# A change to a kernel

A Trainium2 kernel in raw Bass. Each change is traced through the code before it is run; then its result is given, and at the end why.

## The inputs

From the reference program:

~~~python
D_MODEL = 1024
BATCH = 1
SEQ = 1024
DEPTH = 1
CTX_LEN = 256
GRID_W = 64
D_MIX = D_MODEL
D_LRU = D_MIX // 2
LRU_BLOCKS = 8
LRU_BLOCK_W = D_LRU // LRU_BLOCKS
CONV_W = 4
LRU_C = 8.0
GLA_HEADS = 4
D_GLA_V = D_MIX - D_LRU
D_GLA_K = D_GLA_V // 2
GLA_DK = D_GLA_K // GLA_HEADS
GLA_DV = D_GLA_V // GLA_HEADS
GATE_RANK = 16
GATE_TAU = 16.0
GLA_CHUNK = 64
N_EXPERTS = 32
TOP_K = 4
D_EXPERT = D_MODEL
SWIGLU_LIMIT = 7.0
SWIGLU_ALPHA = 1.702
MOE_BLOCK = 128
N_MOD = 6
DEEPNORM_ALPHA = (2.0 * DEPTH) ** 0.25
DEEPNORM_BETA = (8.0 * DEPTH) ** -0.25
LN_EPS = 1e-5
RMS_EPS = 1e-6
SPLIT_SIZES = (D_LRU, D_LRU, D_GLA_K, D_GLA_K, D_GLA_V, D_GLA_V, GATE_RANK)
D_IN = sum(SPLIT_SIZES)
SPLIT_POINTS = tuple(sum(SPLIT_SIZES[:i + 1]) for i in range(len(SPLIT_SIZES) - 1))
kernel_name = "hymba_rglru_gla_moe_dit_layer"
f32 = jnp.float32
~~~

The reference program's inputs, by name, type and shape:

~~~text
x: float32 [1, 1024, 1024]
c: float32 [1, 1024]
ctx: float32 [1, 256, 1024]
c_ctx: float32 [1024]
w_ada: float32 [1, 1024, 6144]
b_ada: float32 [1, 6144]
w_in: float32 [1, 1024, 2576]
conv_w: float32 [1, 4, 512]
conv_b: float32 [1, 512]
lru_wa: float32 [1, 2, 8, 64, 64]
lru_ba: float32 [1, 2, 512]
lru_wx: float32 [1, 2, 8, 64, 64]
lru_bx: float32 [1, 2, 512]
lru_lam: float32 [1, 2, 512]
gla_wa: float32 [1, 2, 16, 256]
gla_ba: float32 [1, 2, 256]
gla_norm_g: float32 [1, 512]
w_out: float32 [1, 1024, 1024]
ln1_g: float32 [1, 1024]
ln1_b: float32 [1, 1024]
w_router: float32 [1, 1024, 32]
b_router: float32 [1, 32]
w_gate: float32 [1, 32, 1024, 1024]
b_gate: float32 [1, 32, 1024]
w_up: float32 [1, 32, 1024, 1024]
b_up: float32 [1, 32, 1024]
w_down: float32 [1, 32, 1024, 1024]
b_down: float32 [1, 32, 1024]
ln2_g: float32 [1, 1024]
ln2_b: float32 [1, 1024]
~~~

## The kernel

This version passes the check below. Parts that the changes do not touch are left out, as marked.

~~~python
import math
from contextlib import ExitStack
import concourse.bass as bass
from concourse import mybir
ALU = mybir.AluOpType
ACT = mybir.ActivationFunctionType
AX_X = mybir.AxisListType.X
F32 = mybir.dt.float32
I32 = mybir.dt.int32
U32 = mybir.dt.uint32
P = 128
BANK = 512
# ... lines 13 to 15 left out
        self.eng, self.sem, self.n = eng, sem, 0
    def link(self, ins):
        self.n += 1
        ins.then_inc(self.sem, 1)
        self.eng.wait_ge(self.sem, self.n)
def layer(nc, x, c, ctx, c_ctx, w_ada, b_ada, w_in, conv_w, conv_b, lru_wa, lru_ba, lru_wx, lru_bx,
          lru_lam, gla_wa, gla_ba, gla_norm_g, w_out, ln1_g, ln1_b, w_router, b_router, w_gate,
          b_gate, w_up, b_up, w_down, b_down, ln2_g, ln2_b, out):
    SEQ, D = x.shape[1], x.shape[2]
# ... lines 25 to 28 left out
    KD = D // P
    NT, NTC = SEQ // P, CTX // P
    D_LRU = conv_w.shape[2]
    JL = D_LRU // P
    DK, DV = 64, 128
# ... lines 34 to 38 left out
    NE, TOPK = w_router.shape[2], 4
# ... lines 40 to 42 left out
    HT, QR = 64, 32
    QW = D // 4
    MAXJ = NE - 1 + SEQ * TOPK // P
    OUTER, INNER = 16, 4
    assert OUTER * INNER >= MAXJ + 1
    JOBS = OUTER * INNER
    JW = JOBS + 4
    GUP, DNP = 8, 4
    NC = 8
    J_TYP, J_ORD, J_E, J_FIRST, J_LIVE, J_NJ, J_STORED, J_THREE = range(8)
    TROWS = OUTER * INNER + 4
    NOTOKEN = 1 << 20
# ... lines 55 to 60 left out
    with ctxs:
        def sb(name, shape, dt=F32):
            return ctxs.enter_context(nc.sbuf_tensor(name, shape, dt))
        def sem(name):
            return ctxs.enter_context(nc.semaphore(name))
        ident = sb("ident", [P, P])
# ... lines 67 to 70 left out
        ada1 = sb("ada1", [P, 2, KD, 2])
        adarow = sb("adarow", [P, 4, D])
# ... lines 73 to 75 left out
        small = sb("small", [P, 64])
        tab = sb("tab", [1, NC * TROWS], I32)
        C_C, C_CTX, C_BADA, C_CONVW, C_CONVB = 0, 8, 16, 32, 48
        C_BA, C_BX, C_LAM, C_GBA, C_GN, NPAR = 52, 60, 68, 76, 80, 84
        AW = 45056
        arena = sb("arena", [P, AW])
        def reg(off, *shape):
            n = 1
            for s in shape:
                n *= s
            assert off + n <= AW
            v = arena[:, off:off + n]
            if len(shape) == 2:
                v = v.rearrange("p (a b) -> p a b", a=shape[0])
            if len(shape) == 3:
                v = v.rearrange("p (a b c) -> p a b c", a=shape[0], b=shape[1])
            if len(shape) == 4:
                v = v.rearrange("p (a b c d) -> p a b c d", a=shape[0], b=shape[1], c=shape[2])
            return v
# ... lines 95 to 98 left out
        QT = reg(O_QT, PAIRS, SEQ)
        KT = reg(O_KT, PAIRS, L)
# ... lines 101 to 128 left out
        O_X1 = 24576
        X1 = reg(O_X1, NT, D)
# ... lines 131 to 133 left out
        h2b = reg(o, 2, D); o += 2048
        h2T = reg(o, KD, P); o += 1024
        ln1r = reg(o, 2, D); o += 2048
        wrt = reg(o, KD, NE); o += 256
# ... lines 138 to 140 left out
        OH = reg(o, NT, TOPK, NE); o += 1024
        Mx = reg(o, NT, NE); o += 256
        Mc = reg(o, NT, NE); o += 256
        lgt = reg(o, NT, NE); o += 256
        mx8 = reg(o, NT, 8); o += 64
        ix8 = reg(o, NT, 8).bitcast(U32); o += 64
        ixf = reg(o, NT, 8); o += 64
# ... lines 148 to 154 stand in the diff
        pos, posi = reg(o, NT, TOPK), reg(o + 32, NT, TOPK).bitcast(I32); o += 64
# ... lines 156 to 162 stand in the diff
        topw = lw[:, 512:544].rearrange("p (t k) -> p t k", t=NT)
        id1 = lw[:, 544:576].rearrange("p (t k) -> p t k", t=NT)
        sidx, sidxq = lw[:, 612:613].bitcast(U32), lw[:, 614:615].bitcast(U32)
        wcol, wcolq = lw[:, 616:617], lw[:, 618:619]
        brt = lw[:, 640:672]
        ioti2 = lw[:, 672:704].bitcast(I32)
        tokid = lw[:, 704:736].bitcast(I32).rearrange("p (t k) -> p t k", t=NT)
        tok1 = lw[:, 736:737].bitcast(I32)
        iota_i = lw[:, 768:896].bitcast(I32)
        o = 1024
        rows2 = lw[:, o:o + 8 * JOBS].rearrange("p (h j a) -> p h j a", h=4, a=2); o += 8 * JOBS
        row_w = lw[:, 0:4 * JW].rearrange("p (h j) -> p h j", h=4)
        tok_f = lw[:, o:o + 4 * JW].bitcast(I32).rearrange("p (h j) -> p h j", h=4); o += 4 * JW
# ... lines 176 to 182 stand in the diff
        st, mv = small[:, 0:12], small[:, 12:14]
        ln_sum, ln_neg, ln_sq, ln_std, ln_r = (small[:, c:c + NT] for c in (16, 24, 40, 48, 56))
# ... lines 185 to 193 left out
        xT = reg(o, KD, P); o += 1024
        gb = reg(o, D); o += 1024
        ub = reg(o, D); o += 1024
        sg = reg(o, D); o += 1024
        aT = reg(o, KD, P); o += 1024
        yb = reg(o, D); o += 1024
# ... lines 200 to 206 stand in the diff
        psall = ctxs.enter_context(nc.psum_tensor("psall", [P, 8 * BANK], F32))
        ps = [psall[:, i * BANK:(i + 1) * BANK] for i in range(8)]
        psG, psU = psall[:, 0:2 * BANK], psall[:, 2 * BANK:4 * BANK]
        psT, psY = psall[:, 4 * BANK:6 * BANK], psall[:, 6 * BANK:8 * BANK]
        FULL = [(0, P, 0, 0, D)]
# ... lines 212 to 218 stand in the diff
        const_ready = sem("const_ready")
        d_par, d_lruw, d_bada, d_wv = sem("d_par"), sem("d_lruw"), sem("d_bada"), sem("d_wv")
# ... lines 221 to 226 left out
        ada_used, ada1_ready, adarow_done = sem("ada_used"), sem("ada1_ready"), sem("adarow_done")
# ... lines 228 to 241 left out
        d_wout, d_ln1 = sem("d_wout"), sem("d_ln1")
        d_xres = [sem("d_xres0"), sem("d_xres1")]
# ... lines 244 to 255 stand in the diff
        d_bias, d_bdn, bias_spread, bdn_spread = sem("d_bias"), sem("d_bdn"), sem("bias_spread"), sem("bdn_spread")
        gu_used, dn_used, gu_free = sem("gu_used"), sem("dn_used"), sem("gu_free")
# ... lines 258 to 262 left out
        gidx_ready, sidx_ready = sem("gidx_ready"), sem("sidx_ready")
# ... lines 264 to 267 left out
        JB = 5
# ... lines 269 to 278 left out
        for n, (kind, j, c0, w) in enumerate(tiles):
# ... lines 280 to 290 left out
        plan, at_job, at_ada, NADA = [("job", i) for i in range(3)], 3, 0, 16
# ... lines 292 to 343 left out
        def _(sp):
# ... lines 345 to 392 left out
            sp.dma_start(wv, win_v[:, :, CV:CV + BANK]).then_inc(d_wv, 16)
# ... lines 394 to 403 left out
            sp.wait_ge(gla_done, 32)
            sp.wait_ge(gla_done, 4)
# ... lines 406 to 415 stand in the diff
                    if u is not None:
                        sp.wait_ge(gu_used, GUP * u + (q + 1))
                    w_v = (w_gate, w_up)[q % 2][0].rearrange("e (q c p) n -> e q p c n", c=2, p=P)[:, q // 2]
                    sp.dma_start(ring[q], w_v[ds(e, 1)].rearrange("a p c n -> p (a c) n")).then_inc(d_gu[q], 16)
            for t in range(NT + 1):
# ... lines 421 to 423 left out
                if t < NT:
                    if t >= 2:
                        sp.wait_ge(x1_ready, t - 1)
                    if t:
                        sp.dma_start(xres[:, t % 2], x[0, t * P:(t + 1) * P, :]).then_inc(d_xres[t % 2], 16)
                if t >= 1:
                    sp.wait_ge(h2_ready, t)
                    sp.dma_start(h2_dram[(t - 1) * P:t * P, :], h2b[:, (t - 1) % 2]).then_inc(h2_stored[(t - 1) % 2], 16)
# ... lines 432 to 488 left out
        def gate_up(pe, kind, u, order_, k0, k1):
# ... lines 490 to 493 left out
            for sweep in sweeps:
                for k in range(k0, k1):
                    for g in range(2):
# ... lines 497 to 502 left out
                        if sweep == "full":
                            for s in range(2):
                                mm = pe.matmul(ps[2 * g + s], xT[:, k, :], w[:, s * BANK:(s + 1) * BANK],
# ... lines 506 to 512 stand in the diff
                            for j in range(4):
                                mm = pe.matmul(ps[2 * g + 1][QR * j:QR * j + QR, 0:QW], xT[:, k, r], w[:, j * QW:(j + 1) * QW],
                                               start=(k == 0), stop=(k == KD - 1), skip_group_check=True)
# ... lines 516 to 565 left out
        def turn(pe, src, n, first=0):
# ... lines 567 to 570 left out
        def _(pe):
# ... lines 572 to 745 left out
            def ranks(T):
                pe.wait_ge(sel_ready, T + 1)
                if T:
                    pe.matmul(ps[7][:, T * NE:(T + 1) * NE], ones[:, :], Mc[:, T - 1, :], start=True, stop=False,
                              skip_group_check=True)
                pe.matmul(ps[7][:, T * NE:(T + 1) * NE], tri[:, :], Mx[:, T, :], start=(T == 0), stop=True,
                          skip_group_check=True).then_inc(rank_mm, 1)
            def out_lru(t):
                if t >= 2:
                    pe.wait_ge(y_gated, 2 * (t - 1))
# ... lines 756 to 759 left out
            def out_gla(t):
                for s in range(2):
                    for k in range(JL, KD):
                        mm = pe.matmul(ps[2 * (t % 2) + s][:, :], YT[:, k, t * P:(t + 1) * P],
# ... lines 764 to 783 stand in the diff
                mm.then_inc(logit_mm, 1)
# ... lines 785 to 790 left out
            turn_outputs(1)
# ... lines 792 to 797 stand in the diff
                if t >= 1:
                    turn_rows(t - 1)
                if t + 2 < NT:
# ... lines 801 to 828 stand in the diff
                pe.alloc_register(f"pe_{n}") for n in ("typ_p", "ord_p", "typ_c", "ord_c", "typ_n", "ord_n", "wait_p", "wait_c"))
# ... lines 830 to 832 left out
            with pe.Fori(0, OUTER) as o4:
                with pe.If(typ_of(pe, typ_p) + typ_of(pe, typ_c) > 0):
                    with pe.Fori(0, INNER) as i4:
# ... lines 836 to 841 stand in the diff
                            by_kind(pe, tp, lambda kind: turn(pe, ub, JOB_KINDS[kind][2] // P, JOB_KINDS[kind][1] // P).then_inc(act_turned, 1))
                            pe.nop()
# ... lines 844 to 850 left out
        def _(act):
# ... lines 852 to 855 left out
            act.activation(small[:, 0:8], small[:, 0:8], ACT.Exp, scale=-1.0).then_inc(cs_ready, 1)
# ... lines 857 to 860 left out
            for n in range(0, 24, 2):
# ... lines 862 to 864 left out
                act.activation(uT_out(n), uT_in(n), ACT.Identity,
                               bias=ada1[:, 0, k, who:who + 1], scale=ada1[:, 1, k, who:who + 1]).then_inc(uT_act, 1)
# ... lines 867 to 996 left out
                scaled(1, T, 0).then_inc(on_act, 1)
# ... lines 998 to 1003 stand in the diff
                if T >= 2:
                    act.wait_ge(x_stored[T % 2], 16 * (T // 2))
# ... lines 1006 to 1016 stand in the diff
            act.wait_ge(tab_ready, 16)
# ... lines 1018 to 1020 left out
            with act.Fori(0, OUTER) as o4:
                with act.If(typ_of(act, typ_p) + typ_of(act, typ_c) > 0):
                    with act.Fori(0, INNER) as i4:
                        u = o4 * INNER + i4
                        with act.If(typ_of(act, typ_p) > 0):
                            act.wait_ge(act_turned, u + 1)
                            act.copy(aT[:, 0:4].rearrange("p k n -> p (k n)"), ps[4]).then_inc(aT_act, 1)
                        with act.If(typ_of(act, typ_c) > 0):
                            act.wait_ge(g_biased, u + 1)
                            act.activation(sg, gb, ACT.Sigmoid, scale=SWIGLU).then_inc(sg_ready, 1)
# ... lines 1031 to 1058 left out
        def _(dve):
# ... lines 1060 to 1299 left out
            dve.wait_ge(adarow_done, NADA + 1)
            nstat = [0]
            def stats(v):
# ... lines 1303 to 1305 left out
                dve.nop().then_inc(var_ready, 1)
                nstat[0] += 1
                dve.wait_ge(std_ready, nstat[0])
# ... lines 1309 to 1316 stand in the diff
                link(dve.tensor_tensor(OH[:, T], iot.unsqueeze(1).to_broadcast([P, TOPK, NE]),
                                       ixf[:, T, 0:TOPK].unsqueeze(2).to_broadcast([P, TOPK, NE]), ALU.is_equal))
                link(dve.tensor_reduce(Mx[:, T], OH[:, T].rearrange("p k e -> p e k"), AX_X, ALU.add))
                if T:
# ... lines 1321 to 1327 stand in the diff
                    dve.wait_ge(iota_ready, 3)
                    link(dve.tensor_copy(iot, ioti2))
# ... lines 1330 to 1335 stand in the diff
                    select(t - 2)
                for s in range(2):
                    q = slice(s * BANK, (s + 1) * BANK)
                    dve.wait_ge(out_mm, 2 * t + s + 1)
                    dve.tensor_tensor(yv[:, q], ps[2 * (t % 2) + s][:, :], adarow[:, 0, q], ALU.mult).then_inc(y_gated, 1)
                dve.wait_ge(y_gated, 2 * t + 2)
# ... lines 1342 to 1345 left out
                if t == 0:
                    dve.wait_ge(d_ln1, 32)
# ... lines 1348 to 1459 stand in the diff
                if kind > 1:
                    mm = dve.tensor_copy(wcol, row_w[:, 0 if kind == 4 else 1, ds(u, 1)])
# ... lines 1462 to 1464 left out
                dve.wait_ge(dn_used, u * DNP + DNP)
# ... lines 1466 to 1479 left out
            def swiglu(u, kind):
# ... lines 1481 to 1498 left out
                dve.wait_ge(sg_ready, u + 1)
# ... lines 1500 to 1514 stand in the diff
            dve.reg_mov(typ_p, 0)
# ... lines 1516 to 1563 left out
        def _(pool):
# ... lines 1565 to 1591 left out
            for t in range(NT):
                pool.wait_ge(x1_ready, t + 1)
                if t == 0:
                    pool.iota(tokid, pattern=[[P, NT], [0, TOPK]], base=0, channel_multiplier=1).then_inc(iota_ready, 1)
                    pool.iota(ioti2, pattern=[[1, NE]], base=0, channel_multiplier=0).then_inc(iota_ready, 1)
                    link(pool.iota(tok1, pattern=[[0, 1]], base=0, channel_multiplier=1))
                    pool.iota(iota_i, pattern=[[1, P]], base=0, channel_multiplier=0).then_inc(iota_ready, 1)
                if t >= 2:
                    pool.wait_ge(h2_stored[t % 2], 16 * (t // 2))
                    pool.wait_ge(h2_turned, 2 * (t - 1))
                link(pool.tensor_tensor(chunked(h2b[:, t % 2]), natural(X1[:, t]), natural(adarow[:, 2]), ALU.mult))
                pool.tensor_tensor(chunked(h2b[:, t % 2]), chunked(h2b[:, t % 2]), natural(adarow[:, 1]), ALU.add).then_inc(h2_ready, 1)
            for b in range(2):
                pool.wait_ge(h2_stored[b], 8 * NT)
            pool.wait_ge(h2_turned, 2 * NT)
            def gather(col, n, kind):
# ... lines 1608 to 1614 stand in the diff
            def scatter(u, kind):
# ... lines 1616 to 1627 left out
                if kind == 4:
                    add_rows(sidx, slice(0, D), 1).then_inc(y_stored, 16)
                if kind == 3:
                    done = pool.value_load(tab[0:1, ds(u * NC + J_THREE, 1)], min_val=16, max_val=16 * NE)
                    add_rows(sidxq, slice(BANK, BANK + QW), 4).then_inc(yq_stored, 16)
                    pool.wait_ge(yq_stored, done)
                    settle(pool)
                if kind in (2, 3):
                    add_rows(sidx, slice(0, BANK), 2).then_inc(y_stored, 16)
# ... lines 1637 to 1659 stand in the diff
                    with pool.Fori(0, INNER) as i4:
# ... lines 1661 to 1668 left out
                        with pool.If(tp > 0):
# ... lines 1670 to 1673 left out
                            pool.nop().then_inc(yb_free, 1)
# ... lines 1675 to 1715 left out
~~~

## The check

Each version is built for the chip and then run in the instruction-level simulator with its race detector on. The run must end, and the outputs must be finite and agree with the reference within bounds. A version can fail by a data race, a semaphore race, a deadlock, NaN or inf, wrong values, a read of memory that it has not written, or a refusal by the build. The simulator fills memory that was never written with NaN and refuses most reads of bytes that still belong to an earlier tile. The race detector takes semaphore waits and drains, with what follows from them, as order. Queue order serves between TensorE's matmuls and transposes, except in the row-tile case below; on another engine it does not order a compute instruction's write after an earlier compute instruction's read, whatever the distance. It also counts as data races, when nothing orders them, two engines on one PSUM bank and 32-partition quadrant, reads included; two matmuls from different row tiles of one tiling mode into one bank and quadrant; and two Pool instructions in which different Q7 cores both read or both write the same 16 partitions, the cores being counted from each operand's start partition. A wait on an engine's compute instruction covers its earlier compute instructions. Most reads of SBUF or PSUM bytes last written under another tensor's name are refused, padding included.

## Change 1, to the kernel above

~~~diff
--- before.py
+++ after.py
@@ -148,7 +148,7 @@
         ev = reg(o, NT, TOPK); o += 32
         iot = reg(o, NE); o += 32
         assert o <= AW
-        o = O_X1 + 8192 + 2048
+        o = 18432
         tmpO = reg(o, NT, TOPK, NE); o += 1024
         Gx = reg(o, NT, NE); o += 256
         rt = reg(o, 16, NE); o += 512
@@ -156,7 +156,15 @@
         slotf, jobf = reg(o, NT, TOPK), reg(o + 32, NT, TOPK); o += 64
         loi, hii = reg(o, NT, TOPK).bitcast(I32), reg(o + 32, NT, TOPK).bitcast(I32); o += 64
         empty = reg(o, 4, JOBS); o += 4 * JOBS
-        assert o <= O_X1 + 8192 + 6144
+        over = reg(o, NT, NE); o += 256
+        first_is = reg(o, NT, P); o += NT * P
+        spread4 = reg(o, P); o += P
+        quarter_of = reg(o, 4); o += 4
+        chunk0 = reg(o, 1); o += 1
+        rank0 = reg(o, NT); o += NT
+        first4 = reg(o, 4); o += 4
+        first_id = reg(o, 4); o += 4
+        assert o <= 24576
         slot_is = reg(O_X1, NT, TOPK, P)
         job_is = reg(O_X1 + 4096, NT, TOPK, JOBS, 2)
         lw = lruw[:, :, :].rearrange("p a b -> p (a b)")
@@ -176,7 +184,7 @@
         assert o <= 2048
         CW = D // 4
         tok_g = reg(O_X1 + 18432, 4, JW).bitcast(I32)
-        gidx = reg(O_X1 + 18432 + 4 * JW, 4).bitcast(U32)
+        gidx = lw[:, 1808:1812].bitcast(U32)
         slots = masks[:, 0, :].bitcast(F32)
         jobcol = masks[:, 1, 0:JOBS].bitcast(F32)
         tabc = small[:, 32:32 + NC].bitcast(I32)
@@ -200,7 +208,8 @@
         ebias = reg(o, 3, D); o += 3072
         assert o <= AW
         xacc = reg(16384, 2, D)
-        brow = reg(O_X1, 3 * D)[0:1, :]
+        brow = adarow[0:1, 0:3, :].rearrange("p a b -> p (a b)")
+        mod2 = ada1[:, :, :, :].rearrange("p a b c -> p (a b c)")[:, 0:2 * KD].rearrange("p (s k) -> p s k", s=2)
         fin = reg(0, NT, D)
         ln2r = reg(8192, 2, D)
         lnx = reg(10240, 2, D)
@@ -212,7 +221,7 @@
         HALF = [(HT * j, HT * j + HT, 0, BANK * j, BANK) for j in range(2)]
         QUARTER = [(QR * j, QR * j + QR, BANK, QW * j, QW) for j in range(4)]
         JOB_KINDS = {4: (FULL, 0, D), 3: (HALF + QUARTER, 0, BANK + QW), 2: (HALF, 0, BANK), 1: (QUARTER, BANK, BANK + QW)}
-        QUARTER_AT = {1: P - QR, 3: HT - QR}
+        QUARTER_AT = {1: 0, 3: HT}
         settled = sem("settled")
         var_ready, std_ready = sem("var_ready"), sem("std_ready")
         vch, ach, pch = sem("vector_chain"), sem("scalar_chain"), sem("pool_chain")
@@ -244,12 +253,12 @@
         out_mm, y_gated, x1_ready, h2_ready, h2_stored, h2_turned, h2T_ready, logit_mm = (
             sem("out_mm"), sem("y_gated"), sem("x1_ready"), sem("h2_ready"), [sem("h2_stored0"), sem("h2_stored1")],
             sem("h2_turned"), sem("h2T_ready"), sem("logit_mm"))
-        d_rt, sel_ready, rank_mm, lgt_read = sem("d_rt"), sem("sel_ready"), sem("rank_mm"), sem("lgt_read")
+        d_rt, sel_ready, rank_mm = sem("d_rt"), sem("sel_ready"), sem("rank_mm")
         list_in, list_mm, list_ready, half_mm = sem("list_in"), sem("list_mm"), sem("list_ready"), sem("half_mm")
         x_scaled, x_stored = sem("x_scaled"), [sem("x_stored0"), sem("x_stored1")]
         iota_ready, top_exp_in, top_exp, tab_stored, tab_ready = (
             sem("iota_ready"), sem("top_exp_in"), sem("top_exp"), sem("tab_stored"), sem("tab_ready"))
-        tab_col, moe_clear = sem("tab_col"), sem("moe_clear")
+        tab_col, moe_clear, mod_turned = sem("tab_col"), sem("moe_clear"), sem("mod_turned")
         y_biased, w_now = sem("y_biased"), sem("w_now")
         d_gu = [sem(f"d_gu{q}") for q in range(GUP)]
         d_dn = [sem(f"d_dn{q}") for q in range(DNP)]
@@ -406,10 +415,7 @@
             sp.dma_start(xres[:, 0], x[0, 0:P, :]).then_inc(d_xres[0], 16)
             for i, v in enumerate((ln1_g, ln1_b)):
                 sp.dma_start(ln1r[:, i], v.partition_broadcast(P).rearrange("p a n -> p (a n)")).then_inc(d_ln1, 16)
-            for j in range(4):
-                for b in range(2):
-                    sp.dma_start(wrt[32 * j:32 * j + 32].rearrange("p (a b) e -> p b a e", a=4)[:, b],
-                                 w_router[0].rearrange("(b j a i) e -> b j i a e", j=4, a=4, i=32)[b, j]).then_inc(d_rt, 16)
+            sp.dma_start(wrt, w_router[0].rearrange("(k p) e -> p k e", p=P)).then_inc(d_rt, 16)
             sp.dma_start(brt, b_router.partition_broadcast(P).rearrange("p a n -> p (a n)")).then_inc(d_rt, 16)
             def gu_pieces(e, u):
                 for q in range(GUP):
@@ -506,7 +512,7 @@
                                                start=(k == 0), stop=(k == KD - 1))
                         if sweep == "half":
                             for j in range(2):
-                                mm = pe.matmul(ps[2 * g][HT * j:HT * j + HT, :], xT[:, k, HT:P], w[:, j * BANK:(j + 1) * BANK],
+                                mm = pe.matmul(ps[2 * g][HT * j:HT * j + HT, :], xT[:, k, 0:HT], w[:, j * BANK:(j + 1) * BANK],
                                                start=(k == 0), stop=(k == KD - 1), skip_group_check=True)
                         if sweep == "quarter":
                             r = slice(QUARTER_AT[kind], QUARTER_AT[kind] + QR)
@@ -764,20 +770,24 @@
                                        wout[:, k, s * BANK:(s + 1) * BANK], start=False, stop=(k == KD - 1))
                     mm.then_inc(out_mm, 1)
             def turn_rows(T):
-                pe.wait_ge(h2_ready, T + 1)
+                pe.wait_ge(x1_ready, T + 1)
                 if T >= 1:
                     pe.wait_ge(h2T_ready, 2 * T)
                 for k in range(KD):
                     mm = pe.transpose(ps[4 + k // 4][:, (k % 4) * P:(k % 4 + 1) * P],
-                                      h2b[:, T % 2, k * P:(k + 1) * P], ident[:, :])
+                                      X1[:, T, k * P:(k + 1) * P], ident[:, :])
                     if k % 4 == 3:
                         mm.then_inc(h2_turned, 1)
+            def first_rows(T):
+                pe.wait_ge(list_in, T + 1)
+                pe.matmul(ps[6][:, 2 * NE:2 * NE + TOPK], first_is[:, T, :], id1[:, T, :], start=(T == 0), stop=(T == NT - 1),
+                          skip_group_check=True).then_inc(list_mm, 1)
             def logits(T):
                 if T == 0:
-                    pe.wait_ge(d_rt, 144)
+                    pe.wait_ge(d_rt, 32)
                 pe.wait_ge(h2T_ready, 2 * T + 2)
                 if T >= 1:
-                    pe.wait_ge(lgt_read, T)
+                    pe.wait_ge(sel_ready, T)
                 for k in range(KD):
                     mm = pe.matmul(ps[6][:, 0:NE], h2T[:, k, :], wrt[:, k, :],
                                    start=(k == 0), stop=(k == KD - 1))
@@ -792,6 +802,11 @@
             out_lru(1)
             pe.wait_ge(gla_done, 32)
             pe.wait_ge(gla_done, 4)
+            pe.wait_ge(adarow_done, NADA + 1)
+            for q in range(2 * KD):
+                mm = pe.transpose(ps[6][:, 2 * NE + 2 * q:2 * NE + 2 * q + 2],
+                                  adarow[0:2, 1 + q // KD, (q % KD) * P:(q % KD + 1) * P], ident[0:2, 0:2])
+            mm.then_inc(mod_turned, 1)
             for t in range(NT + 1):
                 if t < NT:
                     out_gla(t)
@@ -801,28 +816,36 @@
                     out_lru(t + 2)
                 if t >= 1:
                     logits(t - 1)
+            for T in range(NT - 2):
+                first_rows(T)
             ranks(NT - 1)
             pe.matmul(ps[7][:, NT * NE:(NT + 1) * NE], ones[:, :], Mc[:, NT - 1, :], start=True, stop=True,
                       skip_group_check=True).then_inc(rank_mm, 1)
-            for T in range(NT):
-                pe.wait_ge(list_in, T + 1)
-                for k in range(TOPK):
-                    mm = pe.matmul(ps[0][:, 0:2 * JOBS], slot_is[:, T, k, :],
-                                   job_is[:, T, k, :, :].rearrange("p j a -> p (j a)"),
-                                   start=(T == 0 and k == 0), stop=(T == NT - 1 and k == TOPK - 1))
-            mm.then_inc(list_mm, 1)
+            first_rows(NT - 2)
+            first_rows(NT - 1)
             pe.wait_ge(list_ready, 1)
-            for t in range(4):
-                for p0, p1, _, _, _ in QUARTER:
-                    mm = pe.matmul(ps[1][p0:p1, 2 * JOBS * t:2 * JOBS * (t + 1)], ident[:, QR * t:QR * (t + 1)],
+            pe.matmul(ps[6][:, 2 * NE + TOPK:2 * NE + 2 * TOPK], spread4, first4, start=True, stop=True,
+                      skip_group_check=True).then_inc(list_mm, 1)
+            def job_lists():
+                for T in range(NT):
+                    pe.wait_ge(list_in, NT + T + 1)
+                    for k in range(TOPK):
+                        mm = pe.matmul(ps[4][:, 0:2 * JOBS], slot_is[:, T, k, :],
+                                       job_is[:, T, k, :, :].rearrange("p j a -> p (j a)"),
+                                       start=(T == 0 and k == 0), stop=(T == NT - 1 and k == TOPK - 1))
+                mm.then_inc(list_mm, 1)
+                pe.wait_ge(list_ready, 2)
+                for t in range(4):
+                    for p0, p1, _, _, _ in QUARTER:
+                        mm = pe.matmul(ps[5][p0:p1, 2 * JOBS * t:2 * JOBS * (t + 1)], ident[:, QR * t:QR * (t + 1)],
+                                       rows2[:, 0, :, :].rearrange("p j a -> p (j a)"), start=True, stop=True,
+                                       skip_group_check=True)
+                mm.then_inc(half_mm, 1)
+                for p0, p1, _, _, _ in HALF:
+                    mm = pe.matmul(ps[6][p0:p1, 0:2 * JOBS], ident[:, 0:HT],
                                    rows2[:, 0, :, :].rearrange("p j a -> p (j a)"), start=True, stop=True,
                                    skip_group_check=True)
-            mm.then_inc(half_mm, 1)
-            for p0, p1, _, _, _ in HALF:
-                mm = pe.matmul(ps[2][p0:p1, 0:2 * JOBS], ident[:, HT:P],
-                               rows2[:, 0, :, :].rearrange("p j a -> p (j a)"), start=True, stop=True,
-                               skip_group_check=True)
-            mm.then_inc(half_mm, 1)
+                mm.then_inc(half_mm, 1)
             pe.nop().then_inc(act_turned, 1)
             pe.wait_ge(tab_ready, 16)
             typ_p, ord_p, typ_c, ord_c, typ_n, ord_n, wait_p, wait_c = (
@@ -836,6 +859,8 @@
                         u = o4 * INNER + i4
                         t, on_ = typ_of(pe, typ_c), ord_of(pe, ord_c, wait_c)
                         by_kind(pe, t, lambda kind: gate_up(pe, kind, u, on_, 0, KD // 2))
+                        with pe.If(u < 1):
+                            job_lists()
                         tp, op_ = typ_of(pe, typ_p), ord_of(pe, ord_p, wait_p)
                         with pe.If(tp > 0):
                             pe.wait_ge(act_ready, u + 1)
@@ -998,6 +1023,8 @@
             def std(n):
                 act.wait_ge(var_ready, n + 1)
                 act.activation(small[:, 48:49], small[:, 13:14], ACT.Sqrt, bias=eps_ln[:, :]).then_inc(std_ready, 1)
+            act.wait_ge(mod_turned, 1)
+            act.copy(mod2, ps[6][:, 2 * NE:2 * NE + 4 * KD].rearrange("p (s k a) -> p s k a", s=2, a=2)[:, :, :, 0]).then_inc(ada1_ready, 1)
             std(0)
             for T in range(NT):
                 act.wait_ge(x1_ready, T + 1)
@@ -1006,11 +1033,16 @@
                 act.activation(xacc[:, T % 2], X1[:, T], ACT.Copy, scale=ALPHA).then_inc(x_scaled, 1)
                 if T + 1 < NT:
                     std(T + 1)
-                for b in range(2):
+                if T == 0:
+                    act.wait_ge(ada1_ready, 2)
+                for b in range(2 if T + 1 < NT else 1):
                     act.wait_ge(h2_turned, 2 * T + b + 1)
                     if b == 0 and T:
                         act.wait_ge(logit_mm, T)
-                    act.copy(h2T[:, 4 * b:4 * b + 4, :], ps[4 + b][:, :].rearrange("p (a b) -> p a b", b=P)).then_inc(h2T_ready, 1)
+                    for k in range(4 * b, 4 * b + 4):
+                        mm = act.activation(h2T[:, k, :], ps[4 + b][:, (k % 4) * P:(k % 4 + 1) * P], ACT.Identity,
+                                            bias=mod2[:, 0, k:k + 1], scale=mod2[:, 1, k:k + 1])
+                    mm.then_inc(h2T_ready, 1)
             act.wait_ge(top_exp_in, 1)
             act.activation(ev, ev, ACT.Exp).then_inc(top_exp, 1)
             act.nop().then_inc(aT_act, 1)
@@ -1309,8 +1341,7 @@
                 link(dve.reciprocal(small[:, 49:50], small[:, 48:49]))
             def select(T):
                 dve.wait_ge(logit_mm, T + 1)
-                dve.tensor_tensor(lgt[:, T], ps[6][:, 0:NE], brt, ALU.add).then_inc(lgt_read, 1)
-                dve.wait_ge(lgt_read, T + 1)
+                link(dve.tensor_tensor(lgt[:, T], ps[6][:, 0:NE], brt, ALU.add))
                 link(dve.max(mx8[:, T], lgt[:, T]))
                 link(dve.max_index(ix8[:, T], mx8[:, T], lgt[:, T]))
                 link(dve.tensor_copy(ixf[:, T], ix8[:, T]))
@@ -1321,7 +1352,17 @@
                     link(dve.tensor_tensor(Mc[:, T], Mc[:, T - 1], Mx[:, T], ALU.add))
                 else:
                     link(dve.tensor_copy(Mc[:, 0], Mx[:, 0]))
+                if T:
+                    first_ranks(T - 1, T)
                 dve.nop().then_inc(sel_ready, 1)
+                if T:
+                    first_slots(T - 1)
+            def first_ranks(T, done):
+                dve.wait_ge(rank_mm, done)
+                link(dve.tensor_copy(rank0[:, T:T + 1], ps[7][:, T * NE:T * NE + 1]))
+            def first_slots(T):
+                dve.tensor_scalar(first_is[:, T, :], slots, rank0[:, T:T + 1], Mx[:, T, 0:1], ALU.is_equal,
+                                  ALU.mult).then_inc(list_in, 1)
             for t in range(NT):
                 yv = ybuf[:, t % 2]
                 if t == 1:
@@ -1330,6 +1371,13 @@
                     link(dve.tensor_copy(slots, iota_i))
                     link(dve.tensor_copy(jobcol, iota_i[:, 0:JOBS]))
                     link(dve.tensor_scalar(id1, tokid, 1.0, None, ALU.add))
+                    dve.wait_ge(const_ready, 1)
+                    link(dve.tensor_reduce(spread4[:, 0:QR], ident[:, :].rearrange("p (t i) -> p i t", t=4), AX_X, ALU.add))
+                    link(dve.tensor_copy(spread4[:, QR:P].rearrange("p (a i) -> p a i", a=3),
+                                         spread4[:, 0:QR].unsqueeze(1).to_broadcast([P, 3, QR])))
+                    link(dve.tensor_reduce(quarter_of, ident[:, :].rearrange("p (t i) -> p t i", t=4), AX_X, ALU.add))
+                    for a in range(4):
+                        link(dve.memset(chunk0[QR * a:QR * a + QR, :], float(a - 4)))
                 if t >= 2:
                     dve.wait_ge(x1_ready, t - 1)
                 if t >= 2:
@@ -1348,112 +1396,14 @@
                 link(dve.tensor_tensor(yv, yv, ln1r[:, 0], ALU.mult))
                 dve.tensor_tensor(X1[:, t], yv, ln1r[:, 1], ALU.add).then_inc(x1_ready, 1)
             select(NT - 2)
+            dve.wait_ge(h2_turned, 2 * NT)
+            dve.wait_ge(logit_mm, NT - 1)
+            for k in range(4, KD):
+                mm = dve.tensor_scalar(h2T[:, k, :], ps[5][:, (k % 4) * P:(k % 4 + 1) * P], mod2[:, 1, k:k + 1],
+                                       mod2[:, 0, k:k + 1], ALU.mult, ALU.add)
+            mm.then_inc(h2T_ready, 1)
             select(NT - 1)
             dve.tensor_tensor(ev, mx8[:, :, 0:TOPK], mx8[:, :, 0:1].to_broadcast([P, NT, TOPK]), ALU.subtract).then_inc(top_exp_in, 1)
-            dve.wait_ge(h2_turned, 2 * NT)
-            for b in range(2):
-                dve.wait_ge(h2_stored[b], 8 * NT)
-            dve.wait_ge(rank_mm, NT + 1)
-            CNT, NQ, NJ, IJ, JS, NN, IO, ON, T0, T1, PAD, N3, I3 = range(13)
-            r = lambda i: rt[:, i]
-            ri = lambda i: rt[:, i].bitcast(I32)
-            link(dve.tensor_copy(r(CNT), ps[7][:, NT * NE:(NT + 1) * NE]))
-            link(dve.memset(r(ON), 1.0))
-            def cumulative(dst, src):
-                link(dve.tensor_tensor_scan(r(dst), r(ON), r(src), 0.0, ALU.mult, ALU.add))
-            link(dve.tensor_scalar(r(CNT)[:, 0:1], r(CNT)[:, 0:1], 1.0, None, ALU.max))
-            link(dve.tensor_scalar(ri(T0), r(CNT), float(QR - 1), None, ALU.add))
-            link(dve.tensor_scalar(ri(T1), ri(T0), 5, None, ALU.logical_shift_right))
-            link(dve.tensor_copy(r(NQ), ri(T1)))
-            link(dve.tensor_scalar(ri(T0), r(NQ), 3.0, None, ALU.add))
-            link(dve.tensor_scalar(ri(T1), ri(T0), 2, None, ALU.logical_shift_right))
-            link(dve.tensor_copy(r(NJ), ri(T1)))
-            cumulative(IJ, NJ)
-            link(dve.scalar_tensor_tensor(out=r(PAD), in0=r(NJ), scalar=4.0, in1=r(NQ), op0=ALU.mult, op1=ALU.subtract))
-            link(dve.tensor_tensor(r(JS), r(IJ), r(NJ), ALU.subtract))
-            link(dve.scalar_tensor_tensor(out=r(T0), in0=r(JS), scalar=4.0, in1=r(PAD), op0=ALU.mult, op1=ALU.add))
-            link(dve.tensor_scalar(r(T0), r(T0), float(QR), None, ALU.mult))
-            link(dve.tensor_tensor(Gx, ps[7][:, 0:NT * NE].rearrange("p (t e) -> p t e", t=NT),
-                                   r(T0).unsqueeze(1).to_broadcast([P, NT, NE]), ALU.add))
-            link(dve.tensor_tensor(tmpO, OH, Gx.unsqueeze(2).to_broadcast([P, NT, TOPK, NE]), ALU.mult))
-            link(dve.tensor_reduce(pos, tmpO, AX_X, ALU.add))
-            link(dve.tensor_copy(posi, pos))
-            link(dve.tensor_scalar(loi, posi, P - 1, None, ALU.bitwise_and))
-            link(dve.tensor_scalar(hii, posi, 7, None, ALU.logical_shift_right))
-            link(dve.tensor_copy(slotf, loi))
-            link(dve.tensor_copy(jobf, hii))
-            dve.wait_ge(top_exp, 1)
-            sm, rc = small[:, 0:8], small[:, 8:16]
-            link(dve.tensor_reduce(sm, ev, AX_X, ALU.add))
-            link(dve.reciprocal(rc, sm))
-            link(dve.tensor_tensor(topw, ev, rc.unsqueeze(2).to_broadcast([P, NT, TOPK]), ALU.mult))
-            dve.wait_ge(x_scaled, NT)
-            for T in range(0, NT, 2):
-                Ts = slice(T, T + 2)
-                dve.tensor_tensor(slot_is[:, Ts], slots.unsqueeze(1).unsqueeze(1).to_broadcast([P, 2, TOPK, P]),
-                                  slotf[:, Ts].unsqueeze(3).to_broadcast([P, 2, TOPK, P]), ALU.is_equal)
-                link(dve.tensor_tensor(job_is[:, Ts, :, :, 1], jobcol.unsqueeze(1).unsqueeze(1).to_broadcast([P, 2, TOPK, JOBS]),
-                                       jobf[:, Ts].unsqueeze(3).to_broadcast([P, 2, TOPK, JOBS]), ALU.is_equal))
-                link(dve.tensor_tensor(job_is[:, Ts, :, :, 0], job_is[:, Ts, :, :, 1],
-                                       id1[:, Ts].unsqueeze(3).to_broadcast([P, 2, TOPK, JOBS]), ALU.mult))
-                link(dve.tensor_tensor(job_is[:, Ts, :, :, 1], job_is[:, Ts, :, :, 1],
-                                       topw[:, Ts].unsqueeze(3).to_broadcast([P, 2, TOPK, JOBS]), ALU.mult))
-                dve.nop().then_inc(list_in, 2)
-            link(dve.tensor_scalar(r(NN), r(NQ), 1.0, None, ALU.min))
-            cumulative(IO, NN)
-            link(dve.tensor_scalar(r(N3), r(PAD), 1.0, None, ALU.is_equal))
-            cumulative(I3, N3)
-            dve.wait_ge(list_mm, 1)
-            dve.tensor_copy(rows2[:, 0], ps[0][:, 0:2 * JOBS].rearrange("p (j a) -> p j a", a=2)).then_inc(list_ready, 1)
-            dve.wait_ge(half_mm, 1)
-            chunk_ids = ps[1][:, 0:8 * JOBS].rearrange("p (t j a) -> p t j a", t=4, a=2)[:, :, :, 0]
-            for a in range(4):
-                q = slice(QR * a, QR * a + QR)
-                mm = dve.tensor_scalar(tok_g[q, :, 1:1 + JOBS], chunk_ids[q], 4.0, float(a - 4), ALU.mult, ALU.add)
-            link(mm)
-            link(dve.tensor_scalar(tok_g[:, :, 1:1 + JOBS], tok_g[:, :, 1:1 + JOBS], 0.0, None, ALU.max))
-            dve.nop().then_inc(moe_clear, 1)
-            U = small[:, 16:32]
-            uf = U[:, 0:1]
-            link(dve.tensor_scalar(uf, tok1, -1.0, None, ALU.add))
-            link(dve.tensor_scalar(r(T0), r(IJ), uf, None, ALU.is_le))
-            link(dve.tensor_reduce(U[:, 1:2], r(T0), AX_X, ALU.add))
-            link(dve.tensor_scalar(r(T0), iot, U[:, 1:2], None, ALU.is_equal))
-            for i, src in enumerate((JS, PAD, IO, I3)):
-                link(dve.tensor_tensor(r(T1), r(T0), r(src), ALU.mult))
-                link(dve.tensor_reduce(U[:, 3 + i:4 + i], r(T1), AX_X, ALU.add))
-            link(dve.tensor_tensor(U[:, 12:13], uf, U[:, 3:4], ALU.subtract))
-            link(dve.tensor_tensor(U[:, 7:8], uf, r(IJ)[:, NE - 1:NE], ALU.is_lt))
-            link(dve.tensor_scalar(U[:, 8:9], uf, 0.0, None, ALU.is_ge))
-            link(dve.tensor_tensor(U[:, 8:9], U[:, 8:9], U[:, 7:8], ALU.mult))
-            link(dve.tensor_scalar(U[:, 11:12], U[:, 12:13], 0.0, None, ALU.is_equal))
-            link(dve.tensor_tensor(U[:, 9:10], U[:, 11:12], U[:, 4:5], ALU.mult))
-            link(dve.tensor_scalar(U[:, 9:10], U[:, 9:10], -1.0, 4.0, ALU.mult, ALU.add))
-            link(dve.tensor_tensor(tabc[:, J_TYP:J_TYP + 1], U[:, 9:10], U[:, 8:9], ALU.mult))
-            link(dve.tensor_scalar(tabc[:, J_E:J_E + 1], U[:, 1:2], float(NE - 1), None, ALU.min))
-            link(dve.tensor_scalar(tabc[:, J_ORD:J_ORD + 1], U[:, 5:6], 1.0, 16.0, ALU.max, ALU.mult))
-            link(dve.tensor_tensor(tabc[:, J_FIRST:J_FIRST + 1], U[:, 11:12], U[:, 8:9], ALU.mult))
-            link(dve.tensor_copy(tabc[:, J_LIVE:J_LIVE + 1], U[:, 7:8]))
-            link(dve.tensor_copy(tabc[:, J_NJ:J_NJ + 1], r(IJ)[:, NE - 1:NE]))
-            link(dve.tensor_scalar(tabc[:, J_THREE:J_THREE + 1], U[:, 6:7], 1.0, 16.0, ALU.max, ALU.mult))
-            link(dve.tensor_scalar(tabc[:, J_STORED:J_STORED + 1], uf, 1.0, 16.0, ALU.max, ALU.mult))
-            dve.nop().then_inc(tab_col, 1)
-            dve.wait_ge(half_mm, 2)
-            dve.tensor_copy(rows2[:, 1], ps[2][:, 0:2 * JOBS].rearrange("p (j a) -> p j a", a=2))
-            dve.tensor_copy(rows2[:, 2], ps[1][:, 6 * JOBS:8 * JOBS].rearrange("p (j a) -> p j a", a=2))
-            link(dve.tensor_copy(rows2[:, 3], ps[1][:, 2 * JOBS:4 * JOBS].rearrange("p (j a) -> p j a", a=2)))
-            ids, gone = rows2[:, :, :, 0], empty
-            link(dve.tensor_copy(row_w[:, :, 1:1 + JOBS], rows2[:, :, :, 1]))
-            link(dve.tensor_scalar(gone, ids, 0.0, float(NOTOKEN), ALU.is_equal, ALU.mult))
-            link(dve.tensor_scalar(ids, ids, -1.0, None, ALU.add))
-            for h in range(2):
-                q = slice(HT * h, HT * h + HT)
-                link(dve.tensor_scalar(ids[q, 1], ids[q, 1], 2.0, float(h), ALU.mult, ALU.add))
-            for h in range(4):
-                q = slice(QR * h, QR * h + QR)
-                link(dve.tensor_scalar(ids[q, 2:4], ids[q, 2:4], 4.0, float(h), ALU.mult, ALU.add))
-            link(dve.tensor_tensor(tok_f[:, :, 1:1 + JOBS], ids, gone, ALU.add))
-            dve.nop().then_inc(moe_clear, 1)
             def weigh(u, kind, order_):
                 parts, lo, hi = JOB_KINDS[kind]
                 dve.wait_ge(y_dve, u + 1)
@@ -1500,15 +1450,127 @@
                 dve.wait_ge(ug_ready, u + 1)
                 dve.scalar_tensor_tensor(out=ub[:, w], in0=sg[:, w], scalar=s7, in1=ub[:, w], op0=ALU.min,
                                          op1=ALU.mult).then_inc(act_ready, 1)
+            first_ranks(NT - 1, NT + 1)
+            first_slots(NT - 1)
+            CNT, NQ, NJ, IJ, JS, NN, IO, ON, T0, T1, PAD, N3, I3 = range(13)
+            r = lambda i: rt[:, i]
+            ri = lambda i: rt[:, i].bitcast(I32)
+            link(dve.tensor_copy(r(CNT), ps[7][:, NT * NE:(NT + 1) * NE]))
+            link(dve.memset(r(ON), 1.0))
+            def cumulative(dst, src):
+                link(dve.tensor_tensor_scan(r(dst), r(ON), r(src), 0.0, ALU.mult, ALU.add))
+            dve.wait_ge(list_mm, NT)
+            dve.tensor_tensor(first4, ps[6][:, 2 * NE:2 * NE + TOPK], quarter_of, ALU.mult).then_inc(list_ready, 1)
+            link(dve.tensor_scalar(r(CNT)[:, 0:1], r(CNT)[:, 0:1], 1.0, None, ALU.max))
+            link(dve.tensor_scalar(ri(T0), r(CNT), float(QR - 1), None, ALU.add))
+            link(dve.tensor_scalar(ri(T1), ri(T0), 5, None, ALU.logical_shift_right))
+            link(dve.tensor_copy(r(NQ), ri(T1)))
+            dve.wait_ge(list_mm, NT + 1)
+            link(dve.tensor_scalar(first_id, ps[6][:, 2 * NE + TOPK:2 * NE + 2 * TOPK], 4.0, chunk0, ALU.mult, ALU.add))
+            dve.tensor_scalar(gidx.bitcast(I32), first_id, 0.0, None, ALU.max).then_inc(moe_clear, 1)
+            link(dve.tensor_scalar(ri(T0), r(NQ), 3.0, None, ALU.add))
+            link(dve.tensor_scalar(ri(T1), ri(T0), 2, None, ALU.logical_shift_right))
+            link(dve.tensor_copy(r(NJ), ri(T1)))
+            cumulative(IJ, NJ)
+            link(dve.scalar_tensor_tensor(out=r(PAD), in0=r(NJ), scalar=4.0, in1=r(NQ), op0=ALU.mult, op1=ALU.subtract))
+            link(dve.tensor_tensor(r(JS), r(IJ), r(NJ), ALU.subtract))
+            link(dve.tensor_scalar(r(NN), r(NQ), 1.0, None, ALU.min))
+            cumulative(IO, NN)
+            link(dve.tensor_scalar(r(N3), r(PAD), 1.0, None, ALU.is_equal))
+            cumulative(I3, N3)
+            U = small[:, 16:32]
+            uf = U[:, 0:1]
+            link(dve.tensor_scalar(uf, tok1, -1.0, None, ALU.add))
+            link(dve.tensor_scalar(r(T0), r(IJ), uf, None, ALU.is_le))
+            link(dve.tensor_reduce(U[:, 1:2], r(T0), AX_X, ALU.add))
+            link(dve.tensor_scalar(r(T0), iot, U[:, 1:2], None, ALU.is_equal))
+            for i, src in enumerate((JS, PAD, IO, I3)):
+                link(dve.tensor_tensor(r(T1), r(T0), r(src), ALU.mult))
+                link(dve.tensor_reduce(U[:, 3 + i:4 + i], r(T1), AX_X, ALU.add))
+            link(dve.tensor_tensor(U[:, 12:13], uf, U[:, 3:4], ALU.subtract))
+            link(dve.tensor_tensor(U[:, 7:8], uf, r(IJ)[:, NE - 1:NE], ALU.is_lt))
+            link(dve.tensor_scalar(U[:, 8:9], uf, 0.0, None, ALU.is_ge))
+            link(dve.tensor_tensor(U[:, 8:9], U[:, 8:9], U[:, 7:8], ALU.mult))
+            link(dve.tensor_scalar(U[:, 11:12], U[:, 12:13], 0.0, None, ALU.is_equal))
+            link(dve.tensor_tensor(U[:, 9:10], U[:, 11:12], U[:, 4:5], ALU.mult))
+            link(dve.tensor_scalar(U[:, 9:10], U[:, 9:10], -1.0, 4.0, ALU.mult, ALU.add))
+            link(dve.tensor_tensor(tabc[:, J_TYP:J_TYP + 1], U[:, 9:10], U[:, 8:9], ALU.mult))
+            link(dve.tensor_scalar(tabc[:, J_E:J_E + 1], U[:, 1:2], float(NE - 1), None, ALU.min))
+            link(dve.tensor_scalar(tabc[:, J_ORD:J_ORD + 1], U[:, 5:6], 1.0, 16.0, ALU.max, ALU.mult))
+            link(dve.tensor_tensor(tabc[:, J_FIRST:J_FIRST + 1], U[:, 11:12], U[:, 8:9], ALU.mult))
+            link(dve.tensor_copy(tabc[:, J_LIVE:J_LIVE + 1], U[:, 7:8]))
+            link(dve.tensor_copy(tabc[:, J_NJ:J_NJ + 1], r(IJ)[:, NE - 1:NE]))
+            link(dve.tensor_scalar(tabc[:, J_THREE:J_THREE + 1], U[:, 6:7], 1.0, 16.0, ALU.max, ALU.mult))
+            link(dve.tensor_scalar(tabc[:, J_STORED:J_STORED + 1], uf, 1.0, 16.0, ALU.max, ALU.mult))
+            dve.nop().then_inc(tab_col, 1)
             dve.wait_ge(xg_ready, 64)
             turn_rows_in()
-            dve.wait_ge(tab_ready, 16)
             dve.nop().then_inc(aT_dve, 1)
             dve.nop().then_inc(act_ready, 1)
             dve.nop().then_inc(y_dve, 2)
             dve.nop().then_inc(y_biased, 2)
             dve.nop().then_inc(w_now, 1)
             dve.nop().then_inc(gu_free, 1)
+            pad_of = r(PAD).unsqueeze(1).to_broadcast([P, NT, NE])
+            ranks_ = ps[7][:, 0:NT * NE].rearrange("p (t e) -> p t e", t=NT)
+            link(dve.tensor_scalar(r(PAD), r(PAD), float(QR), None, ALU.mult))
+            link(dve.tensor_tensor(over, ranks_, pad_of, ALU.add))
+            link(dve.scalar_tensor_tensor(out=over, in0=over, scalar=float(P), in1=pad_of, op0=ALU.is_ge, op1=ALU.mult))
+            link(dve.scalar_tensor_tensor(out=over, in0=r(JS).unsqueeze(1).to_broadcast([P, NT, NE]), scalar=float(P), in1=over,
+                                          op0=ALU.mult, op1=ALU.add))
+            link(dve.tensor_tensor(Gx, ranks_, over, ALU.add))
+            link(dve.tensor_tensor(tmpO, OH, Gx.unsqueeze(2).to_broadcast([P, NT, TOPK, NE]), ALU.mult))
+            link(dve.tensor_reduce(pos, tmpO, AX_X, ALU.add))
+            link(dve.tensor_copy(posi, pos))
+            link(dve.tensor_scalar(loi, posi, P - 1, None, ALU.bitwise_and))
+            link(dve.tensor_scalar(hii, posi, 7, None, ALU.logical_shift_right))
+            link(dve.tensor_copy(slotf, loi))
+            link(dve.tensor_copy(jobf, hii))
+            dve.wait_ge(top_exp, 1)
+            sm, rc = small[:, 0:8], small[:, 8:16]
+            link(dve.tensor_reduce(sm, ev, AX_X, ALU.add))
+            link(dve.reciprocal(rc, sm))
+            link(dve.tensor_tensor(topw, ev, rc.unsqueeze(2).to_broadcast([P, NT, TOPK]), ALU.mult))
+            dve.wait_ge(x_scaled, NT)
+            dve.wait_ge(h2_ready, NT)
+            for T in range(0, NT, 2):
+                Ts = slice(T, T + 2)
+                dve.tensor_tensor(slot_is[:, Ts], slots.unsqueeze(1).unsqueeze(1).to_broadcast([P, 2, TOPK, P]),
+                                  slotf[:, Ts].unsqueeze(3).to_broadcast([P, 2, TOPK, P]), ALU.is_equal)
+                link(dve.tensor_tensor(job_is[:, Ts, :, :, 1], jobcol.unsqueeze(1).unsqueeze(1).to_broadcast([P, 2, TOPK, JOBS]),
+                                       jobf[:, Ts].unsqueeze(3).to_broadcast([P, 2, TOPK, JOBS]), ALU.is_equal))
+                link(dve.tensor_tensor(job_is[:, Ts, :, :, 0], job_is[:, Ts, :, :, 1],
+                                       id1[:, Ts].unsqueeze(3).to_broadcast([P, 2, TOPK, JOBS]), ALU.mult))
+                link(dve.tensor_tensor(job_is[:, Ts, :, :, 1], job_is[:, Ts, :, :, 1],
+                                       topw[:, Ts].unsqueeze(3).to_broadcast([P, 2, TOPK, JOBS]), ALU.mult))
+                dve.nop().then_inc(list_in, 2)
+            dve.wait_ge(list_mm, NT + 2)
+            dve.tensor_copy(rows2[:, 0], ps[4][:, 0:2 * JOBS].rearrange("p (j a) -> p j a", a=2)).then_inc(list_ready, 1)
+            dve.wait_ge(half_mm, 1)
+            chunk_ids = ps[5][:, 0:8 * JOBS].rearrange("p (t j a) -> p t j a", t=4, a=2)[:, :, :, 0]
+            for a in range(4):
+                q = slice(QR * a, QR * a + QR)
+                mm = dve.tensor_scalar(tok_g[q, :, 1:1 + JOBS], chunk_ids[q], 4.0, float(a - 4), ALU.mult, ALU.add)
+            link(mm)
+            link(dve.tensor_scalar(tok_g[:, :, 1:1 + JOBS], tok_g[:, :, 1:1 + JOBS], 0.0, None, ALU.max))
+            dve.nop().then_inc(moe_clear, 1)
+            dve.wait_ge(half_mm, 2)
+            dve.tensor_copy(rows2[:, 1], ps[6][:, 0:2 * JOBS].rearrange("p (j a) -> p j a", a=2))
+            dve.tensor_copy(rows2[:, 2], ps[5][:, 0:2 * JOBS].rearrange("p (j a) -> p j a", a=2))
+            link(dve.tensor_copy(rows2[:, 3], ps[5][:, 4 * JOBS:6 * JOBS].rearrange("p (j a) -> p j a", a=2)))
+            ids, gone = rows2[:, :, :, 0], empty
+            link(dve.tensor_copy(row_w[:, :, 1:1 + JOBS], rows2[:, :, :, 1]))
+            link(dve.tensor_scalar(gone, ids, 0.0, float(NOTOKEN), ALU.is_equal, ALU.mult))
+            link(dve.tensor_scalar(ids, ids, -1.0, None, ALU.add))
+            for h in range(2):
+                q = slice(HT * h, HT * h + HT)
+                link(dve.tensor_scalar(ids[q, 1], ids[q, 1], 2.0, float(h), ALU.mult, ALU.add))
+            for h in range(4):
+                q = slice(QR * h, QR * h + QR)
+                link(dve.tensor_scalar(ids[q, 2:4], ids[q, 2:4], 4.0, float(h), ALU.mult, ALU.add))
+            link(dve.tensor_tensor(tok_f[:, :, 1:1 + JOBS], ids, gone, ALU.add))
+            dve.nop().then_inc(moe_clear, 1)
+            dve.wait_ge(tab_ready, 16)
             typ_p, ord_p, typ_c, ord_c, typ_n, ord_n, wait_p, wait_c = (
                 dve.alloc_register(f"dve_{n}") for n in ("typ_p", "ord_p", "typ_c", "ord_c", "typ_n", "ord_n", "wait_p", "wait_c"))
             rows_in, rows_n, wait_n = (dve.alloc_register(f"dve_{n}") for n in ("rows_in", "rows_n", "wait_n"))
@@ -1608,7 +1670,9 @@
                 pool.tensor_copy(gidx.bitcast(I32).unsqueeze(2), tok_g[:, :, col]).then_inc(gidx_ready, 1)
                 pool.wait_ge(gidx_ready, n)
                 settle(pool)
-                for t in range(4 - kind, 4):
+                rows_in(kind)
+            def rows_in(kind):
+                for t in range(kind):
                     pool.indirect_dma_start(out=xg[:, CW * t:CW * (t + 1)], out_offset=None,
                                             in_=h2_dram.rearrange("a (j n) -> (a j) n", n=CW),
                                             in_offset=bass.IndirectOffsetOnAxis(ap=gidx[:, t:t + 1], axis=0)).then_inc(xg_ready, 16)
@@ -1637,23 +1701,25 @@
                 if kind == 1:
                     add_rows(sidxq, slice(BANK, BANK + QW), 4).then_inc(y_stored, 16)
             pool.wait_ge(moe_clear, 1)
-            gather(slice(1, 2), 1, 4)
-            pool.wait_ge(moe_clear, 2)
-            pool.wait_ge(tab_ready, 16)
-            for b in range(2):
-                pool.wait_ge(x_stored[b], 8 * NT)
-            pool.nop().then_inc(dn_used, DNP)
+            rows_in(4)
+            pool.nop().then_inc(gidx_ready, 1)
+            pool.wait_ge(d_bias, 32)
+            pool.partition_broadcast(ebias[:, 0:2].rearrange("p a n -> p (a n)"), brow[:, 0:2 * D]).then_inc(bias_spread, 16)
             pool.nop().then_inc(yb_free, 1)
             pool.nop().then_inc(sidx_ready, 1)
+            pool.wait_ge(tab_ready, 16)
             pool.wait_ge(xT_ready, 1)
+            pool.wait_ge(moe_clear, 2)
             t2 = pool.value_load(tab[0:1, 2 * NC + J_TYP:2 * NC + J_TYP + 1], min_val=0, max_val=4)
             by_kind(pool, t2, lambda kind: gather(slice(2, 3), 2, kind))
             def spread_rows():
                 pool.partition_broadcast(ebias[:, 0:2].rearrange("p a n -> p (a n)"), brow[:, 0:2 * D]).then_inc(bias_spread, 16)
             def spread_down():
                 pool.partition_broadcast(ebias[:, 2], brow[:, 2 * D:3 * D]).then_inc(bdn_spread, 16)
-            pool.wait_ge(d_bias, 32)
-            spread_rows()
+            pool.wait_ge(moe_clear, 3)
+            for b in range(2):
+                pool.wait_ge(x_stored[b], 8 * NT)
+            pool.nop().then_inc(dn_used, DNP)
             with pool.Fori(0, OUTER) as o4:
                 live = pool.value_load(tab[0:1, ds(o4 * (INNER * NC) + J_LIVE, 1)], min_val=0, max_val=1)
                 with pool.If(live > 0):
~~~

### Trace

1. Hunks in order.
- Scratch moves from 34816 to 18432; `over`, `first_is`, `spread4`, `quarter_of`, `chunk0`, `rank0`, `first4`, `first_id` are added.
- `gidx` moves into `lw[:, 1808:1812]`.
- `brow` moves into `adarow`; `mod2` is laid over `ada1`.
- `QUARTER_AT` becomes 0 and HT, and the half rows become `0:HT`.
- `lgt_read` goes and `mod_turned` comes.
- `wrt` is one natural load; `d_rt` waits for 32.
- PE: `turn_rows` turns X1, `first_rows` uses bank 6 columns 64:68, the modulation transposes use bank 6 columns 64:96, and `job_lists` moves into the job loop on banks 4, 5 and 6.
- ACT fills `mod2` and applies scale and bias while evacuating h2T.
- DVE: `select` gains `first_ranks` and `first_slots`, evacuates the last half of h2T, and its table and list work is reordered.
- Pool: the first gather uses `gidx` directly, the bias spread is earlier, and the `dn_used` priming is later.

2. Space. Scratch: 1024+256+512+64+64+64+256 = 2240 columns, then 256+1024+128+4+1+8+4+4 = 1429, total 3669. 18432+3669 = 22101, below 24576. In `lw`, 1024+512+272 = 1808, so `gidx` starts exactly after `tok_f`, inside the asserted 2048. `xacc` ends at 18432. What else occupied 18432 to 24576 is in lines left out. `dn_used` is now primed only after `moe_clear` 3 and `x_stored`, which suits a down-weight ring there.

3. `brow` over `adarow`: can the bias load overwrite rows still being read? SP itself waits `h2_ready` up to NT in its printed loop. Pool's reads of rows 1 and 2 are covered by that. Pool waited `x1_ready` NT, so DVE's row 0 reads are covered, and PE's transposes of `adarow` precede `out_mm` in PE order. The exact position of the bias DMA is left out, but if it comes after that loop it is ordered.

4. `mod2`. For q = 0 the transpose takes `adarow[0:2, 1, 0:128]` to columns 64:66; q = 15 takes row 2, columns 896:1024, to 94:96. The view `[:, :, :, 0]` gives shift at s = 0 and scale at s = 1, matching `bias=mod2[:, 0...]`, `scale=mod2[:, 1...]`. `act.wait_ge(ada1_ready, 2)` precedes the first use. DVE's later use follows `logit_mm`, hence ACT's h2T work. Turning X1 in natural order agrees with the natural `wrt`.

5. `h2T_ready`, now from two engines. ACT gives 2 per T for T = 0..6 (14) and 1 for T = 7; DVE gives the sixteenth. `turn_rows(7)` waits for 14; can DVE's increment stand in for one of ACT's? DVE first waits `h2_turned` 16, which PE reaches only after that wait. `logits(7)` waits for 16, needing both engines. No substitution.

6. Bank 7 with the new `first_ranks`. In `select(T)` DVE waits `rank_mm` T, reads `ps[7]`, links, then increments `sel_ready`. PE's `ranks(T)` waits `sel_ready` T+1, so it starts only after that read. For the last one, `first_ranks(NT - 1, NT + 1)` waits for both final rank matmuls.

7. Bank 6, has-written bits. `first_rows(0)` has `start=True`, and 1..7 accumulate. A `logits` matmul in between would clear the bits over the whole bank, but all `logits` calls precede the `first_rows` loop in PE order. The accumulation survives; `spread4` begins a new group only after that group is closed.

8. Bank 6, two engines. DVE reads it in `select(T)`: `dve.tensor_tensor(lgt[:, T], ps[6][:, 0:NE], brt, ALU.add)`. Which PE writes may come next?
- T = 0: DVE reads after `logit_mm` 1. The next writer, `logits(1)`, does `pe.wait_ge(sel_ready, T)` for 1, incremented after the read. Ordered.
- T = 3: `logits(4)` waits `sel_ready` 4. Ordered.
- T = 7: `logits(7)` waits `sel_ready` 7, covering `select(6)`. It increments `logit_mm` to 8, releasing DVE's read in `select(7)`. The next printed bank 6 write on PE is `first_rows(0)`, from `for T in range(NT - 2)`, which waits `list_in` 1.

9. Is `list_in` late enough to cover that last read? `select(T)` ends with `first_slots(T - 1)`, making `list_in` equal T: 1 in `select(1)`, 6 in `select(6)`. `first_rows(0)` to `first_rows(5)` need 1 to 6, all given by `select(6)`, which DVE finishes before evacuating the last half of h2T, hence before `logits(7)` can begin. None of those waits holds PE back. DVE's read starts on `logit_mm` 8 while PE moves to `ps[6][:, 2 * NE:2 * NE + TOPK]`, all 128 partitions. The wait that would cover the read, `sel_ready` 8 in `ranks(NT - 1)`, stands after the loop.

10. Could the six lines left out after `mm.then_inc(logit_mm, 1)` close it? Earlier `ranks` calls must be somewhere unseen, but `ranks(6)` waits only for `sel_ready` 7. The printed `ranks(NT - 1)` is the call that waits for 8. No visible edge runs from the `select(7)` read to `first_rows(0)`. The columns differ (0:32 against 64:68), but the Trainium skill's PSUM page states that a different address in the same bank and quadrant still collides, and the check counts it as a race.

11. Remaining places. `first_rows(6)` and `(7)` come after `sel_ready` 8, so they do not meet that read. `job_lists` writes bank 6 after `list_ready` 2, past DVE's `first_id` read. DVE's `slot_is` writes over X1 wait `x_scaled` and `h2_ready` NT. For quarters, `rows2[:, 2]` takes t = 0 and `rows2[:, 3]` takes t = 2, matching `QUARTER_AT` 0 and 64. PE emits `job_lists` after `gate_up` of job 0, needing only `xT` and the primed `gu_free`, which DVE gives before its list waits; no cycle shows.

12. Forecast. The unordered pair is DVE's read of bank 6 in `select(7)` and PE's writes in `first_rows(0..5)`. It is reached on every run, as soon as the last logits are done and before any job. Deadlock or wrong values from unseen lines would come later. A data race on the PSUM bank is the expected first failure.

Verdict before the run: it fails with a data race (chance of passing: 12 in 100).

### Result

The version failed with a data race.

~~~text
PsumBankConflict: PSUM bank conflict (core 0): DVE READ(psall) and the earlier PE WRITE(psall) both use PSUM bank 6, partitions 0-31, and nothing orders them: the earlier instruction is PE instruction #1384 and engine DVE is only synchronized with PE instructions through #1376.
Prior Instruction I-2256 :  PE Matmult wait:S[list_in]>=6 out=[dt.float32@psall_set+3136:[[4096, 128], [1, 4]]] in=[dt.float32@lruw_set+564:[[2048, 128], [1, 4]], dt.float32@arena_set+21568:[[45056, 128], [1, 128]]] start_tensor_calc=False stop_tensor_calc=False tile_size=(128, 128) tile_position=(0, 0)  update:S[list_mm]++1
Current Instruction I-5043 : DVE TensorTensor wait:S[logit_mm]>=8 out=[dt.float32@arena_set+44768:[[45056, 128], [1, 32]]] in=[dt.float32@psall_set+3072:[[4096, 128], [1, 32]], dt.float32@lruw_set+640:[[2048, 128], [1, 32]]] op=AluOpType.add  update:S[vector_chain]++1
~~~

## Trying a fix

Steps 8 to 10 found this fault. The DVE read at psall 3072 waits `logit_mm` 8; the PE write at 3136, after `list_in` 6, is `first_rows(5)`. A repair needs `sel_ready` 8 before the early loop; `ranks(NT - 1)` already has it.

~~~diff
--- before.py
+++ after.py
@@ -817,7 +817,7 @@
                 if t >= 1:
                     logits(t - 1)
+            ranks(NT - 1)
             for T in range(NT - 2):
                 first_rows(T)
-            ranks(NT - 1)
             pe.matmul(ps[7][:, NT * NE:(NT + 1) * NE], ones[:, :], Mc[:, NT - 1, :], start=True, stop=True,
                       skip_group_check=True).then_inc(rank_mm, 1)
~~~

`sel_ready` 8 follows the bank 6 read of `select(7)`, so all `first_rows` calls now come after it. Before that increment DVE waits only for `logit_mm` 8 and `rank_mm` 7, which no moved matmul supplies, so no cycle appears. Sums in bank 6 and counts of `list_mm` stay as they were. The main risk is a second fault in the moved job lists or in left-out lines that this early race hid. Chance of passing: 77 in 100.

The patched version passed the check.

The run confirms that the order before `first_rows(0)` was missing; the patched version was not run on a chip. It cures the fault, but gives up overlapping six `first_rows` products with `select(7)`, and `sel_ready` 8 comes later than the read. "A repair needs `sel_ready` 8" is too strong: any order after that read, or another free bank, would serve. "waits only" holds inside `select(7)`; `dve.wait_ge(h2_turned, 2 * NT)` stands before it.

## Why change 1 failed

The rule goes by bank and 32-partition quadrant, so disjoint columns do not help. The check applies it, and the Trainium skill's page on PSUM states it.

In the kernel before the change the same read was safe. PE's next printed work after the last logits was `ranks(NT - 1)` on bank 7, behind `sel_ready`, then the lists on bank 0.

A run on a chip would be harmed when the two overlap: that page reports error 1004 and wrong reads. Not run on a chip.

The trace in hindsight. The forecast was right, and by the reported cause. Steps 8 and 9 decided it.

Step 11 is false where it says job 0 is "needing only `xT` and the primed `gu_free`". PE also runs `pe.wait_ge(tab_ready, 16)` before the job loop. DVE gives `tab_col` before it waits for the products of `job_lists`, so that wait does not by itself close a cycle.

The end of step 2 and step 3's place for the bias DMA rest on left-out lines, as does step 10's guess at the earlier `ranks` calls. The check of the patched version reports no fault for those places, nor for the `h2T_ready` count of step 5.

To carry over. When new matmuls are put into spare columns of a PSUM bank that another engine still reads in the same 32-partition quadrants, check that a wait covering the last read stands before the first new write. A semaphore raised one tile earlier does not cover it, and neither do disjoint columns.
